# A change to a kernel

A Trainium2 kernel in raw Bass. Each change is traced through the code before it is run; then its result is given, and at the end why.

## The inputs

From the reference program:

~~~python
D_MODEL = 1024
BATCH = 1
SEQ = 256
DEPTH = 1
HEAD_DIM = 64
ROT_DIM = HEAD_DIM // 4
ROPE_THETA = 500000.0
NORM_EPS = 1e-6
NEG_INF = -1e30
BIG = 1e30
A_HEADS = 8
A_BLOCK = 256
A_TOPK = 3
A_QBLOCK = 64
B_HEADS = 8
B_KV_HEADS = 2
B_GROUP = B_HEADS // B_KV_HEADS
CMP_LEN = 32
CMP_STRIDE = 16
CMP_HIDDEN = 256
SLC_BLOCK = 64
SLC_TOPN = 16
WINDOW = 512
B_QBLOCK = 64
PEER_HEADS = 8
PEER_NKEYS = 128
PEER_N = PEER_NKEYS * PEER_NKEYS
PEER_QDIM = 256
PEER_HALF = PEER_QDIM // 2
PEER_TOPK = 16
PEER_CHUNK = 128
A_WIDTH = A_HEADS * HEAD_DIM
B_WIDTH = B_HEADS * HEAD_DIM
B_KV_WIDTH = B_KV_HEADS * HEAD_DIM
N_BRANCH = 2
IN_COLS = 3 * A_WIDTH + B_WIDTH + 6 * B_KV_WIDTH + 3 * B_HEADS + N_BRANCH * D_MODEL
DEPTH_2 = 2
N_MIXERS = 2
N_ATTN_LAYERS = (DEPTH_2 + 1) // 2
N_POOL_LAYERS = DEPTH_2 // 2
GRID_W = 64
EPS = 1e-6
N_HEADS = D_MODEL // HEAD_DIM
N_KV_HEADS = 4
GQA_GROUP = N_HEADS // N_KV_HEADS
Q_BLOCK = 128
ROPE_THETA_2 = 10000.0
ROPE_PAIRS = HEAD_DIM // 4
def setup_inputs(seed=0):
    out = dict(first_inputs(seed))
    for name, value in second_inputs(seed + 1).items():
        if name != "x":
            out[name + "_2"] = value
    return out
def setup_inputs(seed=0):
    import zlib
    import numpy as np
    out = dict(_drawn_inputs(seed))
    spreads = {}
    factors = {'b_merge': 2.994,
     'a_q_g': 4.592,
     'a_k_g': 3.921,
     'b_q_g': 3.898,
     'b_kc_g': 6.066,
     'b_ks_g': 5.519,
     'b_kw_g': 5.397,
     'cmp_pos_k': 4.72,
     'cmp_k_b1': 8.0,
     'cmp_k_b2': 8.0,
     'cmp_v_b1': 5.614,
     'cmp_v_b2': 3.386,
     'attn_norm_2': 4.946,
     'attn_q_gain_2': 8.0,
     'attn_k_gain_2': 7.574,
     'xattn_norm_2': 7.773,
     'mem_norm_2': 5.405,
     'ffn_conv_b_2': 3.004}
    for name, (base, spread) in spreads.items():
        noise = np.random.default_rng([zlib.crc32(name.encode()), seed]).standard_normal(out[name].shape)
        drawn = base * np.exp(spread * noise) if base else spread * noise
        out[name] = __import__('jax').numpy.asarray(drawn.astype(out[name].dtype))
    for name, factor in factors.items():
        out[name] = (out[name] * factor).astype(out[name].dtype)
    return out
~~~

## The kernel

This version passes the check below. Parts that the changes do not touch are left out, as marked.

~~~python
from contextlib import ExitStack
import numpy as np
import concourse.bass as bass
from concourse import mybir
F32 = mybir.dt.float32
F32R = mybir.dt.float32r
U32 = mybir.dt.uint32
BF16 = mybir.dt.bfloat16
ALU = mybir.AluOpType
ACT = mybir.ActivationFunctionType
AXX = mybir.AxisListType.X
P = 128
S = 256
T = S // P
D = 1024
KD = D // P
# ... lines 17 to 29 left out
PEER_HEADS, NKEYS, TOPK = 8, 128, 16
# ... lines 31 to 38 left out
UNIT_COLS = 1024
ROT = 16
RAW = 8
NSPLIT = 4
# ... lines 43 to 61 left out
        if i == 0:
            out += [("xk", 1, c) for c in range(2, 4)]
        out += [("ffu", i, c) for c in range(2 * NF)] + [("ffd", i, k) for k in range(NF)]
    return out
UNITS = weight_units()
UNIT = {name: n for n, name in enumerate(UNITS)}
CHOICE = UNIT[("wq", 0)]
WIN_END = UNIT[("mg", 0)]
OUT0 = UNIT[("out", 0)]
FIRST2 = UNIT[("xk", 1, 0)]
PRELOAD = 48
ALONE, ALONE_END = FIRST2, len(UNITS)
EARLY, BEFORE = 16, 8
V_RING = 16
def queries_behind(hp):
    return range(2 * hp + 3, min(2 * hp + 5, PEER_HEADS))
def bank_groups():
    out = [(("win", n, t), "da"[t]) for n in range(N_WIN) for t in range(T)]
    out += [(("mg", 0), "a")] + [(("win2", kv), "d") for kv in range(2)]
    out += [(("mg", g), "a") for g in range(1, 4)]
    out += [(("hid", kv), "d") for kv in range(2)] + [(("mg", 4), "a")]
    out += [(("hidT", kv), "d") for kv in range(2)] + [(("mg", 5), "a")]
    out += [(("c2", kv), "d") for kv in range(2)] + [(("mg", 6), "a")]
    out += [(("qkt", m), "ad"[m % 2]) for m in range(7)] + [(("mg", 7), "m"), (("kcT",), "d")]
    out += [(("scmp", g), "d") for g in range(KV_HEADS)] + [(("ya", p), "d") for p in range(4)]
    out += [(("pct", m), "a") for m in range(4)] + [(("yb", r), "d") for r in range(4)]
    out += [(("up", f), "d") for f in range(KD)]
    out += [(("pq", g), "a") for g in range(3)]
    for hp in range(4):
        out += [(("sc", m), "a") for m in (2 * hp, 2 * hp + 1)] + [(("pq", g), "a") for g in queries_behind(hp)]
    out += [(("xk", 0, g), "a") for g in range(4)] + [(("ua", e), "a") for e in range(BEFORE - 1)]
    out += [(("et", m), "a") for m in range(3)] + [(("ua", e), "a") for e in range(BEFORE - 1, EARLY)]
    out += [(("xk", 1, 0), "a")]
    out += [(("qkv", n, t), "da"[t]) for n in range(3) for t in range(T)]
    out += [(("xv1", 0, t), "a") for t in range(T)]
    for i in range(DEPTH2):
        if i == 0:
            out += [(("qkt2", m), "a") for m in range(3)] + [(("xvb", 0), "x"), (("qkt2", 3), "a"), (("xvb", 1), "x"), (("qkt2", 4), "a")]
            for p in range(8):
                out += [(("y2", p), "d"), (("pt2", p), "t")]
        else:
            out += [(("pm", g), "d") for g in range(2)] + [(("xk", 1, 2), "a")] + [(("pm", g), "d") for g in range(2, 4)]
            out += [(("py", t, g), "d") for g in range(2) for t in range(T)] + [(("xk", 1, 3), "a")]
        out += [(("xq", i, g), "a") for g in range(4)] + [(("yx", i, h), "d") for h in range(X_HEADS)]
        out += [(("xk", 1, 1), "a")] if i == 0 else []
        out += [(("ffu", i, f), "d") for f in range(NF)]
    return out
GROUPS = bank_groups()
GROUP = {name: q for q, (name, _) in enumerate(GROUPS)}
RING = 4
def freed(q):
    who = GROUPS[q][1]
    return who, sum(1 for _, w in GROUPS[:q + 1] if w == who)
FILLED = {"attn": 0, "ffn0": 1, "x1": 3}
NORMS = ["norm1", "mem", "norm2", "attn", "x0", "ffn0", "pool", "x1", "ffn1", "final"]
TURNS = ["norm1", "norm2", "mem0", "mem1", "attn", "x0", "ffn0", "x1", "ffn1"]
GAINS_OF = TURNS + ["pool"]
WIDE = ["out", "xv0", "peer", "wo", "xo0", "ffd0", "xo1", "ffd1"]
JOBS = {"ab": 0, "self": 24, "x0": 40, "x1": 44}
class Columns:
    def __init__(self, at=0):
        self.at = at
    def take(self, n):
        self.at += n
        return slice(self.at - n, self.at)
SM = Columns()
IDENT, EPSC, GAINS, IOTA = SM.take(P), SM.take(1), SM.take(len(GAINS_OF) * KD), SM.take(NKEYS)
SMALL1 = IOTA.start
CONV, BMERGE, PKEYS = SM.take(DEPTH2 * 2 * NF * 4), SM.take(2 * KD), SM.take(2 * NKEYS)
ROPE1, ROPE2 = SM.take(2 * T * 8), SM.take(2 * T * 2 * 16)
HG1, HC1, HG2 = SM.take(5 * ROT), SM.take(5), SM.take(2 * HD)
L1 = Columns()
MASK, CMASK, CANY, CPOS = L1.take(T * S), L1.take(T * N_CMP), L1.take(T), L1.take(2 * 16)
CB1, CB2, CW2, KCG = L1.take(2 * CMP_HID), L1.take(2 * HD), L1.take(2 * 2 * HD), L1.take(HD)
def block_stack(nc: bass.Bass, x, mem, weights, expert_u, expert_v, small, layer1, band, wide_gains, out):
    with ExitStack() as ctx:
        def sb(name, shape, dt=F32):
            return ctx.enter_context(nc.sbuf_tensor(name, shape, dt))
        def sem(name):
            return ctx.enter_context(nc.semaphore(name))
# ... lines 142 to 154 stand in the diff
        first_v = early.enter_context(nc.sbuf_tensor("first_v", [P, UNIT_COLS], F32))
        early.close()
        wexp = sb("wexp", [P, 2, 2, S], F32R)
        raw0 = sb("raw0", [P, 4, UNIT_COLS])
        PS = [ctx.enter_context(nc.psum_tensor(f"bank{b}", [P, 512], F32)) for b in range(8)]
        ident = smalls[:, IDENT]
        iota = smalls[:, IOTA]
        eps = smalls[:, EPSC]
        gains = smalls[:, GAINS].rearrange("p (n k) -> p n k", k=KD)
        conv = smalls[:, CONV].rearrange("p (i f c) -> p i f c", i=DEPTH2, c=4)
        pkeys = smalls[:, PKEYS].rearrange("p (h n) -> p h n", h=2)
        rope1 = smalls[:, ROPE1].rearrange("p (c t j) -> p c t j", c=2, t=T)
        rope2 = smalls[:, ROPE2].rearrange("p (c t a j) -> p c t a j", c=2, t=T, a=2)
        def tensor(scope, name, *dims, dt=F32):
            return scope.enter_context(nc.sbuf_tensor(name, [P, *dims], dt))
        def area(t, cols, *dims, dt=None):
            v = t[:, cols.take(int(np.prod(dims)))]
            if dt is not None:
                v = v.bitcast(dt)
            names = " ".join(f"d{i}" for i in range(len(dims)))
            sizes = {f"d{i}": d for i, d in enumerate(dims)}
            return v.rearrange(f"p ({names}) -> p {names}", **sizes) if len(dims) > 1 else v
        def f32(ap):
            return ap.bitcast(F32)
        first = ExitStack()
        raw1a = tensor(first, "raw1a", 4, UNIT_COLS)
        X1 = tensor(first, "X1", T, D)
        layer = ExitStack()
        mgate = tensor(layer, "mgate", KD, 2, S)
        H1 = mgate[:, 0:4, :, :].rearrange("p k b s -> p (k b s)").rearrange("p (t d) -> p t d", t=T)
        projv = tensor(layer, "projv", T, PROJ - NORMED)
        tensor(layer, "line_after_projv", 80)
        yT = tensor(layer, "yT", 2, 2, 4, S, dt=F32R)
        inner = ExitStack()
        projq = tensor(inner, "projq", T, NORMED)
        c = Columns()
        projq_flat = projq[:, :, :].rearrange("p t n -> p (t n)")
        Pr, PT = area(projq_flat, c, 4, T, S), area(projq_flat, c, 2, T, S)
        blocksT = tensor(inner, "blocksT", 2, 2, 16, 2, N_CMP, dt=F32R)
        attn1 = tensor(inner, "attn1", 20 * S + 2048 + L1.at + 2000)
        c = Columns()
        qkT, SMx = area(attn1, c, 14, S), area(attn1, c, 2, T, S)
        sq1 = attn1[:, 0:2 * T * 512].rearrange("p (b t n) -> p b t n", b=2, t=T)
        pcT = area(attn1, c, B_HEADS, S)
        c.at = 20 * S
        rtmp1 = area(attn1, c, 2, T, 8, ROT)
        c.at = 20 * S
        blocks = area(attn1, c, 2, 16, 2, N_CMP)
        ropeg1 = area(attn1, c, 2, 5, T, ROT)
        qcol = area(attn1, c, 2)
        c.at = 20 * S + 2048
        consts1 = area(attn1, c, L1.at)
        gate3 = area(attn1, c, T, 3 * B_HEADS)
        hstat1 = area(attn1, c, 3, T, N_NORMED)
        hid = area(attn1, c, 2, CMP_HID)
        hidT = area(attn1, c, 2, 2, 2 * N_CMP)
        kvc = area(attn1, c, 2, KV_HEADS, HD)
        ctmp = area(attn1, c, 2, KV_HEADS, HD)
        cst = area(attn1, c, 3, KV_HEADS)
        kcT = area(attn1, c, 16)
        scmp = area(attn1, c, 16, 16)
        cred = area(attn1, c, 3, 16)
        assert c.at <= 20 * S + 2048 + L1.at + 2000
        inner.close()
        inner = ExitStack()
        merged = tensor(inner, "merged", 2, KD, S, dt=F32R)
        uptmp = tensor(inner, "uptmp", 2, 2, S)
        inner.close()
        layer.close()
        mask = consts1[:, MASK].rearrange("p (t n) -> p t n", t=T)
        cmask = consts1[:, CMASK].rearrange("p (t n) -> p t n", t=T)
        cany = consts1[:, CANY]
        cpos = consts1[:, CPOS].rearrange("p (v k) -> p v k", v=2)
        cb1 = consts1[:, CB1].rearrange("p (v n) -> p v n", v=2)
        cb2 = consts1[:, CB2].rearrange("p (v n) -> p v n", v=2)
        cw2 = consts1[:, CW2].rearrange("p (v k n) -> p v k n", v=2, k=2)
        kcg = consts1[:, KCG]
        choice = ExitStack()
        Hp = tensor(choice, "Hp", T, D)
# ... lines 234 to 240 stand in the diff
        srep = area(pick, c, 2, NKEYS)
        v16 = area(pick, c, T, PEER_HEADS, 2, TOPK)
        i16 = area(pick, c, T, PEER_HEADS, 2, TOPK, dt=U32)
        cand = area(pick, c, T, PEER_HEADS, N_CAND)
        crep = area(pick, c, 2, N_CAND)
        tv = area(pick, c, T, PEER_HEADS, TOPK)
        ti = area(pick, c, T, PEER_HEADS, TOPK, dt=U32)
        tab = area(pick, c, 2, T * PEER_HEADS * TOPK, dt=U32)
        ptab = area(pick, c, 4 * T * PEER_HEADS * TOPK // 2, dt=BF16).rearrange("p (a t k h) -> p a t k h", a=4, t=T, k=TOPK)
        at16 = area(pick, c, T * PEER_HEADS * TOPK, dt=BF16).rearrange("p (s n) -> p s n", s=2)
        i16b = area(pick, c, TOPK * T * PEER_HEADS, dt=BF16).rearrange("p (j s t h) -> p j s t h", j=TOPK, s=2, t=T)
        onehot16 = pq[:, :, :].rearrange("p a t -> p (a t)").bitcast(BF16).rearrange("p (j n) -> p j n", j=TOPK)
        ex = area(pick, c, 2, T, TOPK * PEER_HEADS)
        tvk = area(pick, c, T, TOPK, PEER_HEADS)
        gsum = area(pick, c, 2, T, PEER_HEADS)
        hT32 = tensor(choice, "hT32", KD, S)
        memT_flat = f32(memT[:, :, :, :]).rearrange("p a k s -> p a (k s)")
        choice.close()
        first.close()
        run = ExitStack()
        gates = tensor(run, "gates", NKEYS, S)
        run.close()
        eT = raw0[:, 1, 0:3 * S].rearrange("p (k t) -> p k t", k=3)
        hots = raw0[:, 2:4, :].rearrange("p b (w j n) -> p b w j n", w=2, j=4)
        ones = act_e[:, :, :].rearrange("p b (j n) -> p b j n", j=SCALED)
        def early_raw(e):
            if e < BEFORE:
                return sb_raw(e), e, 1
            buffers = [(early_u[:, 0, :], BEFORE), (raw0[:, 0, :], 0), (early_u[:, 1, :], BEFORE + 1)]
            at, n = buffers[(e - BEFORE) % 3]
            return at, n, (e - BEFORE) // 3 + (2 if n == 0 else 1)
        def v_raw(e):
            if e == 0:
                return first_v[:, :]
            return raw0[:, (2, 3, 1)[(e - 1) % 3] if e < V_RING else 2 + e % 2, :]
        def v_raw_free(e):
            if e < V_RING:
                return e - 2 if e > 3 else 0
            return max(b for b in range(1, e) if (2, 3, 1)[(b - 1) % 3] == 2 + e % 2 or b >= V_RING and b % 2 == e % 2) + 1
        second = ctx.enter_context(ExitStack())
        raw1b = tensor(second, "raw1b", 4, UNIT_COLS)
        X2 = tensor(second, "X2", T, D)
        H2 = tensor(second, "H2", T, D)
        inner = ExitStack()
        tensor(inner, "keys_of_kv_in", 2048)
        memk_hi = tensor(inner, "memk_hi", KD, S, dt=F32R)
        inner.close()
        kv_in = tensor(second, "kv_in", 2, 2048)
        kxT = kv_in[:, 0, :].rearrange("p (k s) -> p k s", k=KD)
        vx = kv_in[:, 1, :].rearrange("p (t d) -> p t d", t=T)
        wideg = tensor(second, "wideg", 2, D)
        bandm = tensor(second, "bandm", 8, S)
        inner = ExitStack()
        oT = tensor(inner, "oT", 2, KD, S, dt=F32R)
        memT2_flat = f32(oT[:, :, :, :]).rearrange("p a k s -> p (a k s)")
        kout2 = bandm
        qkv = tensor(inner, "qkv", T, QKV)
        qkv_flat = qkv[:, :, :].rearrange("p t n -> p (t n)")
        qxT = qkv_flat[:, 0:KD * S].rearrange("p (k t) -> p k t", k=KD)
        qkT2 = tensor(inner, "qkT2", 12, S)
        rtmp2 = tensor(inner, "rtmp2", T, 4, 8, 2, 16)
        late = ExitStack()
        memk_lo = tensor(late, "memk_lo", KD, S, dt=F32R)
        late.close()
        probs2 = tensor(inner, "probs2", 3072)
        c = Columns()
        Pr2, PT2 = area(probs2, c, 4, T, S), area(probs2, c, 2, T, S)
        sq2 = probs2[:, 0:2 * T * 512].rearrange("p (b t n) -> p b t n", b=2, t=T)
        hstat2 = tensor(inner, "hstat2", 3, T, 20)
        inner.close()
        inner = ExitStack()
        ff = tensor(inner, "ff", 2, NF, S, dt=F32R)
        cv = tensor(inner, "cv", 2, 2, S)
        inner.close()
        def head_block(n, end, src, sq, st):
            width = min(512, end - 512 * n)
            heads = slice(8 * n, 8 * n + width // HD)
            return src[:, :, 512 * n:512 * n + width], sq[:, n % 2, :, 0:width], [st[:, w, :, heads] for w in range(3)]
        def head_block1(n):
            return head_block(n, NORMED, projq, sq1, hstat1)
# ... lines 321 to 405 left out
        def wait_expert_slot(eng, u):
            if u - FIRST2 < 2:
                eng.wait_ge(a_full, NKEYS - 1 - EARLY + u - FIRST2)
            elif u - FIRST2 == 2:
                eng.wait_ge(a_v, BEGIN + NKEYS - 1)
# ... lines 411 to 514 left out
        block = ctx.enter_context(nc.Block())
        @block.sync
        def _(sp):
# ... lines 518 to 586 left out
            for i in range(PRELOAD, NKEYS // 2):
# ... lines 588 to 599 left out
            for s in range(4):
                if s < 2:
                    sp.wait_ge(u_lo, NKEYS - 1 - EARLY + s)
                else:
                    sp.wait_ge(v_lo, NKEYS - 1 + s - 2)
# ... lines 605 to 627 left out
        def _(pe):
# ... lines 629 to 639 left out
            def weights_of(*name):
# ... lines 641 to 643 left out
                return lambda part: wsplit[:, u % NSPLIT, part, :]
# ... lines 645 to 770 left out
            def last_gate(c):
                ins = feature_tile(bank(("mg", 7))[:, c * S:(c + 1) * S], ("mg", 14 + c), HT)
                if c == 1:
                    ins.then_inc(last_gate_full, 1)
            def last_gate_half(w, half):
                for k in range(4 * half, 4 * half + 4):
                    mm3(bank(("mg", 7))[:, 0:S], lambda a: w(a)[:, k, :], lambda b: HT[:, b, k, :], k == 0, k == KD - 1)
# ... lines 778 to 872 left out
            token_major("win", N_WIN, HT, "norm1", PROJ - 512 * (N_WIN - 1))
            def merge_gates(gs):
                for g in gs:
                    b = open_bank(("mg", g))
                    for c in range(2):
                        ins = feature_tile(b[:, c * S:(c + 1) * S], ("mg", 2 * g + c), HT)
# ... lines 879 to 962 left out
            feature_groups(("pq",), ("wq",), range(3), HT, "norm2")
            for m in range(8):
# ... lines 965 to 973 left out
                if t == 1:
                    feature_groups(("pq",), ("wq",), queries_behind(hp), HT)
# ... lines 976 to 979 left out
            def early_step(e, k):
# ... lines 981 to 985 left out
                ins = mm(state["bank"][:, 0:S], at[:, k * NKEYS:(k + 1) * NKEYS], tokens[:, k, :], k == 0, k == KD - 1)
# ... lines 987 to 1020 left out
            def times_u(e, s):
# ... lines 1022 to 1024 left out
                w = tiles_of(lambda part: wsplit[:, s, part, :], k=KD)
                by_hi, by_lo = PS[s][:, 0:S], PS[s][:, :].rearrange("p (b n) -> p b n", b=2)
                for k in range(KD):
                    mm(by_lo, w(0)[:, k, :], HT[:, :, k, :], k == 0, k == KD - 1, skip_group_check=True)
                    ins = mm(by_hi, w(1)[:, k, :], HT[:, 0, k, :], False, k == KD - 1, skip_group_check=True)
                ins.then_inc(a_full, 1)
            def times_v(e, s, stop=False, start=False):
                pe.wait_ge(v_lo, e + 1)
                pe.wait_ge(a_w, e + (1 + BEGIN))
                for t in range(T):
                    for h in range(2):
                        ins = mm3(PS[4 + 2 * t + h][:, :], lambda a: wexp[:, s, a, tok(t)],
                                  lambda b: wsplit[:, 2 + s, b, h * 512:(h + 1) * 512], start, stop, skip_group_check=True)
# ... lines 1038 to 1051 left out
            with pe.Fori(EARLY // 2 + 1, NKEYS // 2) as i:
# ... lines 1053 to 1055 left out
            times_v(NKEYS - 1, 1, stop=True)
# ... lines 1057 to 1071 left out
            token_major("qkv", 3, HT, "attn")
# ... lines 1073 to 1085 left out
            for i in range(DEPTH2):
# ... lines 1087 to 1120 left out
                feature_groups(("xq", i), ("xq", i), range(4), HT, f"x{i}")
# ... lines 1122 to 1135 left out
                feature_groups(("ffu", i), ("ffu", i), range(NF), HT, f"ffn{i}")
                wide(f"ffd{i}", ("ffd", i), ff, NF, lambda k: pe.wait_ge(conv_m, NF * i + k + 1))
        @block.gpsimd
        def _(pool):
            def lo_turn(i, n0, slots):
                for s in slots:
                    pool.wait_ge(w_hi, i * RAW + (s + 1))
                    pool.tensor_tensor(wsplit[:, s % NSPLIT, 1, :], sb_raw(n0 + s), f32(wsplit[:, s % NSPLIT, 0, :]),
# ... lines 1144 to 1165 left out
            def u_second_part(s):
                pool.tensor_tensor(wsplit[:, s, 1, :], raw0[:, s, :], f32(wsplit[:, s, 0, :]), ALU.subtract).then_inc(u_lo, 1)
# ... lines 1168 to 1178 left out
            with pool.Fori(2, (NKEYS - EARLY) // 2) as i:
# ... lines 1180 to 1183 left out
        def _(act):
            split, limit, halves = [0], [FIRST2], [0]
            def split_to(u1):
                for u in range(split[0], min(u1, limit[0])):
                    act.wait_ge(w_landed[u % RAW], 16 * (u // RAW + 1))
                    if FIRST2 <= u < FIRST2 + NSPLIT:
                        wait_expert_slot(act, u)
                    elif u >= NSPLIT:
                        act.wait_ge(w_freed, u - NSPLIT + 1)
                    if UNITS[u][0] == "pool":
                        act.wait_ge(pool_scaled, UNITS[u][1] + 1)
                    act.activation(wsplit[:, u % NSPLIT, 0, :], sb_raw(u), ACT.Copy).then_inc(w_hi, 1)
# ... lines 1196 to 1319 left out
            norm_out("norm1", HT)
# ... lines 1321 to 1377 left out
            norm_out("norm2", HT)
# ... lines 1379 to 1444 left out
            def first_part(landed, turn, used, count, made, slot, src):
                act.wait_ge(landed, turn)
                act.wait_ge(used, count)
                act.activation(wsplit[:, slot, 0, :], src, ACT.Copy).then_inc(made, 1)
# ... lines 1449 to 1455 left out
            for e in range(2):
# ... lines 1457 to 1459 left out
                act.activation(wsplit[:, 2 + e, 0, :], v_raw(e), ACT.Copy).then_inc(v_hi, 1)
# ... lines 1461 to 1473 left out
            with act.Fori(EARLY // 2 + 1, NKEYS // 2 - 1) as i:
                for s in range(2):
                    block_parts(i, s)
            gelu(NKEYS - 2, 0)
            first_part(v_landed[1], 8 * (NKEYS - V_RING), a_v, NKEYS - 2 + BEGIN, v_hi, 3, raw0[:, 3, :])
            limit[0] = len(UNITS)
            split_to(FIRST2 + 1)
            gelu(NKEYS - 1, 1)
# ... lines 1482 to 1484 left out
            norm_out("attn", HT)
# ... lines 1486 to 1504 left out
            for i in range(DEPTH2):
# ... lines 1506 to 1519 left out
                norm_out(f"x{i}", HT)
# ... lines 1521 to 1536 left out
                norm_out(f"ffn{i}", HT)
# ... lines 1538 to 1560 left out
        def _(dve):
            links, split, limit = [0], [0], [CHOICE]
            def split_to(u1):
                for u in range(split[0], min(u1, limit[0])):
                    if u % 2 == 0 or u < WIN_END or OUT0 <= u < CHOICE or ALONE <= u < ALONE_END:
                        dve.wait_ge(w_hi, u + 1)
                        dve.tensor_tensor(wsplit[:, u % NSPLIT, 1, :], sb_raw(u), f32(wsplit[:, u % NSPLIT, 0, :]),
# ... lines 1568 to 1772 left out
            norm_out("norm1", HT)
# ... lines 1774 to 1851 left out
            norm_out("norm2", HT)
# ... lines 1853 to 1881 left out
            def pick():
# ... lines 1883 to 1886 left out
                o4 = onehot16[:, :, :].rearrange("p j (a k h) -> p (j a) k h", k=TOPK, h=PEER_HEADS)
                choices = i16b[:, :, :, :, :].rearrange("p j s t h -> p (j s t) h")
                link(dve.tensor_tensor(o4, o4, choices.unsqueeze(2).to_broadcast([P, TOPK * 2 * T, TOPK, PEER_HEADS]), ALU.mult))
# ... lines 1890 to 1914 left out
            for t in range(T):
                for rows_i, width, to in cand_rows(cand[:, t]):
                    n = rows_i.stop - rows_i.start
                    ins = dve.tensor_tensor(to, v16[:, t, :, 0, rows_i].unsqueeze(3).to_broadcast([P, PEER_HEADS, n, width]),
                                            v16[:, t, :, 1, 0:width].unsqueeze(2).to_broadcast([P, PEER_HEADS, n, width]), ALU.add)
            link(ins)
            for t in range(T):
                for h in range(PEER_HEADS):
# ... lines 1923 to 1929 left out
            pick()
# ... lines 1931 to 1933 left out
            dve.tensor_tensor(tvk[:, :, :, :], by_rank(tv[:, :, :, :]),
                              gsum[:, 1, :, :].unsqueeze(2).to_broadcast([P, T, TOPK, PEER_HEADS]), ALU.mult).then_inc(ex_done, 1)
            wait_first_units_used(dve)
            wait_freed(dve, ("et", 2))
            for g in range(S // 4):
                if g >= 2:
                    dve.wait_ge(hot_by_a, g - 1)
                dve.tensor_tensor(ones[:, g % 2, :, :], iota.unsqueeze(1).to_broadcast([P, SCALED, NKEYS]),
                                  eT[:, 1, 4 * g:4 * g + SCALED].unsqueeze(2).to_broadcast([P, SCALED, NKEYS]),
# ... lines 1943 to 1945 left out
                dve.tensor_tensor(hots[:, g % 2, 0, :, :], iota.unsqueeze(1).to_broadcast([P, 4, NKEYS]),
                                  eT[:, 0, 4 * g:4 * g + 4].unsqueeze(2).to_broadcast([P, 4, NKEYS]), ALU.is_equal)
# ... lines 1948 to 1954 left out
            def v_second_part(e, s):
                dve.wait_ge(v_hi, e + 1)
                src = v_raw(e) if isinstance(e, int) else raw0[:, 2 + s, :]
                dve.tensor_tensor(wsplit[:, 2 + s, 1, :], src, f32(wsplit[:, 2 + s, 0, :]),
# ... lines 1959 to 1982 left out
            for e in range(1, EARLY):
                weigh(e, e % 2)
                if e == EARLY - 1:
                    dve.wait_ge(u_hi, 1)
                    dve.tensor_tensor(wsplit[:, 0, 1, :], raw0[:, 0, :], f32(wsplit[:, 0, 0, :]), ALU.subtract).then_inc(u_lo, 1)
                v_second_part(e, e % 2)
            v_second_part(EARLY, 0)
            with dve.Fori(EARLY // 2, NKEYS // 2 - 1) as i:
# ... lines 1991 to 1994 left out
            add_halves(NKEYS - 2, 0)
            weigh(NKEYS - 2, 0)
            v_second_part(NKEYS - 1, 1)
            add_halves(NKEYS - 1, 1)
            weigh(NKEYS - 1, 1)
# ... lines 2000 to 2009 left out
            norm_out("attn", HT)
# ... lines 2011 to 2021 left out
            for i in range(DEPTH2):
# ... lines 2023 to 2039 left out
                            dve.tensor_tensor(o, o, bank(("py", t, g2))[:, :], ALU.add).then_inc(pool_done, 1)
                            dve.wait_ge(pool_done, T * g2 + t + 1)
                            dve.sem_inc(bank_freed["d"], 1)
                norm_out(f"x{i}", HT)
# ... lines 2044 to 2048 left out
                norm_out(f"ffn{i}", HT)
# ... lines 2050 to 2093 left out
def weight_arrays(a):
# ... lines 2095 to 2115 left out
    put(("pool",), a["pool_w_2"][0].reshape(2, 4, P, S).transpose(0, 2, 1, 3).reshape(2, P, UNIT_COLS))
# ... lines 2117 to 2159 left out
def lay_out(a):
# ... lines 2161 to 2168 left out
    small = np.concatenate(
        [np.eye(P, dtype=np.float32), np.full((P, 1), EPS, np.float32)] + [by_partition(g) for g in gains]
        + [on_all(np.arange(NKEYS, dtype=np.float32)), conv, by_partition(a["b_merge"][0].reshape(-1)), a["peer_k1"][0].T, a["peer_k2"][0].T,
# ... lines 2172 to 2180 left out
    return {
        "x": a["x"], "mem": a["mem_2"],
        "weights": np.stack([units[name] for name in UNITS]),
        "expert_u": a["peer_u"][0].reshape(NKEYS, NKEYS, KD, P).transpose(0, 3, 2, 1).reshape(NKEYS, P, KD * NKEYS),
        "expert_v": a["peer_v"][0].reshape(NKEYS, NKEYS, D),
# ... lines 2186 to 2200 left out
~~~

## The check

Each version is built for the chip and then run in the instruction-level simulator with its race detector on. The run must end, and the outputs must be finite and agree with the reference within bounds. A version can fail by a data race, a semaphore race, a deadlock, NaN or inf, wrong values, a read of memory that it has not written, or a refusal by the build. The simulator fills memory that was never written with NaN and refuses most reads of bytes that still belong to an earlier tile.

## Change 1, to the kernel above

~~~diff
--- before.py
+++ after.py
@@ -142,13 +142,18 @@
         smalls = sb("smalls", [P, SM.at])
         stat = sb("stat", [P, 11])
         att = sb("att", [P, 3, 4, T])
-        HT = sb("HT", [P, 2, KD, S], F32R)
+        HT = sb("HT", [P, 2, KD, S + 20], F32R)[:, :, :, 0:S]
+        sb("line_after_HT", [P, 64])
         early = ExitStack()
         early_a = early.enter_context(nc.sbuf_tensor("early_a", [P, EARLY, S], F32))
+        early.enter_context(nc.sbuf_tensor("gap_of_slot_2", [P, 8], F32))
         early_u = early.enter_context(nc.sbuf_tensor("early_u", [P, 2, UNIT_COLS], F32))
+        early.enter_context(nc.sbuf_tensor("gap_of_slot_3", [P, 8], F32))
         hT32_moved = early.enter_context(nc.sbuf_tensor("hT32_moved", [P, KD, S], F32))
         early.close()
-        wsplit = sb("wsplit", [P, NSPLIT, 2, UNIT_COLS], F32R)
+        wsplit = sb("wsplit", [P, NSPLIT, 2 * UNIT_COLS + 4], F32R)[:, :, 0:2 * UNIT_COLS]\
+            .rearrange("p s (a n) -> p s a n", a=2)
+        sb("line_after_wsplit", [P, 112])
         root_table = stat[:, 10:11]
         ropeg = sb("ropeg", [P, 2, 4, T, 2, 16])
         act_e = sb("act_e", [P, 2, S])
@@ -234,7 +239,7 @@
         kout = tensor(choice, "kout", KD, S)
         memN = tensor(choice, "memN", T, D)
         memT = tensor(choice, "memT", 2, KD, S, dt=F32R)
-        pick = tensor(choice, "pick", 16 * S + T * PEER_HEADS * 2 * NKEYS + 6500)
+        pick = tensor(choice, "pick", 16 * S + T * PEER_HEADS * 2 * NKEYS + 5400)
         c = Columns()
         pq = area(pick, c, 16, S)
         sc = area(pick, c, T, PEER_HEADS, 2, NKEYS)
~~~

### Trace

1. Hunk 1: `HT` rows grow from 256 to 276 words and are sliced back to `0:S`. `line_after_HT` (64 words) is added. Two 8-word gaps enter the `early` overlay. Each `wsplit` slot grows from 2048 to 2052 words, is sliced to 2048 and viewed as `p s a n`. `line_after_wsplit` (112 words) is added. Hunk 2: `pick` loses 1100 words, so `hT32` moves down 4400 bytes. No semaphore, PSUM bank, wait or instruction changes.

2. Do the new views keep the shape that readers expect? `HT` is still [P,2,8,256]. `mm(by_lo, w(0)[:, k, :], HT[:, :, k, :]` has free dims 2 and 256, the half step now 8*276 = 2208 words, and 512 output columns. The Trainium skill allows 512 fp32 columns per bank. Partitions stay in dim 0. A view merging k and s would fail, but no printed line merges those dims of `HT`; bodies such as `norm_out` are left out.

3. In `wsplit`, 2048 contiguous words split into a=2, n=1024. `wsplit[:, s, part, :]` is 1024 contiguous words at 2052*s + 1024*part, and `f32(...)` changes no element size. Pad words 2048..2051 of a slot are outside every view, so the NaN fill there is unread.

4. Does the overlay still pair early buffers with the same slots? In words from the `wsplit` start: slots hold data at 0..2048, 2052..4100, 4104..6152, 6156..8204. `early_a` is 0..4096: entries 0-7 end at 2048 in slot 0; entry 8 starts at 2048 in the pad and continues in slot 1; entry 15 ends at 4096 in slot 1. With the gap, `early_u` is 4104..6152, exactly slot 2.

5. After the second gap `hT32_moved` starts at 6160, four words past slot 3's start, and ends at 8208. Does it run out of the region? `wsplit` holds 4*2052 = 8208 words, so it ends at the boundary, its last four words in slot 3's pad. No early buffer meets a different slot's data, so existing slot waits cover the same conflicts. `first_v` is entered after `act_e` and still lies under `wexp`, 1024 words each.

6. Does `pick` still hold its areas? After `pq` and `sc` (4096 each), the listed sizes are 256+512+512 (`srep`, `v16`, `i16`), 256+256+512 (`tv`, `ti`, `tab`), 512+256+256 (`ptab`, `at16`, `i16b`), 512+256+32 (`ex`, `tvk`, `gsum`): 4128. `cand` and `crep` add 18*N_CAND. With 5400 available, N_CAND may reach 70. Its definition is left out; the pairs with (i+1)(j+1) <= 16 number 50, giving 5028.

7. Where does `hT32` land? Before `pick`: 16384 + 8192*4 + 16384 = 65536 bytes. New `pick` is 54368, so `hT32` is 119904..128096; before it was 124304..132496. `gates` covers 0..131072 of the same area. Formerly k=7 of `hT32` lay beyond `gates`; now all eight lie under it. Can a late read of k=7 now meet a gate write? Rows k=0..5 were already wholly under `gates`, and `hT32_moved` exists as the copy for the later steps. The copying and gate-write lines are left out; a wait for the whole copy and for the earlier steps' reads of `hT32` itself covers the move.

8. Space, bytes. `smalls` is 982+16*NF words; NF is unprinted. At NF=22: 5336. Then `stat` and `att` about 160, HT 17664+256, wsplit 32832+448, ropeg 2048, act_e 2048, wexp 4096, raw0 16384: about 81272. With `gates`, 212344. The Trainium skill puts the usable size at about 208 KiB, 212992. The choice stack is 128096+81272 = 209368; with the old `pick` it would be 213768, over. The first-layer stack is 24576+16384+8384+320+16384+14336+7680+42816 = 130880, taking NORMED as 1792 and PROJ as 2840, below `gates`. The second stack through `hstat2` is about 127456; the `ff` one is 114688 at NF=22. Slack is about 650 bytes, thin but positive.

9. Do alignments hold? The gaps are 32 bytes, `wsplit` 32832 = 32*1026, and `hT32` starts at 32*3747 from its base. Every fp32 start is a multiple of 4.

10. The riskiest new access is `hT32_moved` at 6160..8208, closed by `2 * UNIT_COLS + 4` giving 8208 words. Remaining doubts are N_CAND, the thin space margin and unseen flattening of `HT`; none shows a fault. The forecast is a pass.

Verdict before the run: it passes the check (chance of passing: 81 in 100).

### Result

The version passed the check. It also gave the right result on a Trainium2 chip.

## Why change 1 passed

A near version failed with a data race:

~~~text
RaceCondition: Single-core race (core 0)
WRITE(wsplit) without proper synchronization with prior op READ(hT32_moved) which is PE instruction #2500, but this WRITE is only synchronized with PE instructions through #2499.
Prior Instruction I-3854 :  PE Matmult wait:S[bank_freed_by_scalar]>=56 out=[dt.float32@bank4_set:[[512, 128], [1, 256]]] in=[dt.float32@hT32_moved_set:[[2048, 128], [1, 256]], dt.float32@raw0_set:[[4096, 128], [1, 128]]] start_tensor_calc=True stop_tensor_calc=False tile_size=(128, 128) tile_position=(0, 0) 
[cut]
~~~

From that version to this one:

~~~diff
--- before.py
+++ after.py
@@ -147,5 +147,7 @@
         early = ExitStack()
         early_a = early.enter_context(nc.sbuf_tensor("early_a", [P, EARLY, S], F32))
+        early.enter_context(nc.sbuf_tensor("gap_of_slot_2", [P, 8], F32))
         early_u = early.enter_context(nc.sbuf_tensor("early_u", [P, 2, UNIT_COLS], F32))
+        early.enter_context(nc.sbuf_tensor("gap_of_slot_3", [P, 8], F32))
         hT32_moved = early.enter_context(nc.sbuf_tensor("hT32_moved", [P, KD, S], F32))
         early.close()
~~~

The padding moves the slots of `wsplit` to a step of 2052 words: 0, 2052, 4104 and 6156. The `early` buffers lie over the same bytes under other names, and the waits of the slot writers are sized for the buffer that sits in each slot. That pairing is where the change could most easily break.

With both gaps, `early_a` ends at 4096, `early_u` takes 4104..6152, exactly slot 2, and `hT32_moved` takes 6160..8208, inside slot 3 and its pad.

Without them, `early_u` would start at 4096, four words inside slot 1's data, which ends at 4100. `hT32_moved` would start at 6144, eight words inside slot 2's data, which ends at 6152.

The message fits the second overlap. A write of `wsplit` was ordered with PE only through #2499, while #2500 still read `hT32_moved`. That matmul has `start_tensor_calc=True`, so it is the k = 0 read, words 0..255 of the buffer. The writer is cut off, and these words also reach into slot 3. They still do in the version that passed, at 6160..6416, so the racing write is one of slot 2. It is in part 1 (5128..6152), as in `wsplit[:, 2 + s, 1, :]`; part 0 ends at 5128.

The rule, that a write over bytes that a prior op reads needs an order after that read, comes from the message. Either gap alone would move `hT32_moved` to 6152, where slot 2's data ends; the two together move it to 6160, so this overlap is gone. A race from the four-word overlap alone is not run.

The trace in hindsight. The forecast was right. Steps 4 and 5 decided it: they place `early_u` at 4104..6152 and `hT32_moved` at 6160..8208, so neither meets another slot's data. 

Step 5's "existing slot waits cover the same conflicts" rested on left-out waits, as did step 7's wait for the whole copy into `hT32_moved`. Step 6 guessed N_CAND as 50 and step 8 took NF as 22; the flattening of `HT` in step 2 also depended on unseen lines. The pass settles that the kernel builds, fits and has no race reported there, but it does not confirm those two numbers.

Step 5 did not work out the layout without the gaps, where an eight-word overlap gives the near version's race.

To carry over. When a padded stride moves the slots of a buffer that shares bytes with other named buffers, lay both out in words and check that each overlaid buffer still touches only the slot whose waits protect it.
